# A change to a kernel

A Trainium2 kernel in raw Bass. Each change is traced through the code before it is run; then its result is given, and at the end why.

## The inputs

From the reference program:

~~~python
D_MODEL = 1024
BATCH = 1
SEQ = 512
DEPTH = 1
CHUNK = 64
EPS = 1e-6
POOL_WINDOWS = (2, 4, 8, 16)
POOL_WIDTH = D_MODEL
POOL_GROUP = POOL_WIDTH // len(POOL_WINDOWS)
LRU_WIDTH = D_MODEL
LRU_BLOCKS = 16
LRU_BLOCK = LRU_WIDTH // LRU_BLOCKS
CONV_WIDTH = 4
LRU_C = 8.0
SB_HEADS = 8
SB_HEAD_DIM = 128
SB_WIDTH = SB_HEADS * SB_HEAD_DIM
Q_BLOCK = 128
N_BRANCH = 3
IN_COLS = POOL_WIDTH + LRU_WIDTH + 3 * SB_WIDTH + N_BRANCH * D_MODEL
D_FF = ((8 * D_MODEL + 3 * 256 - 1) // (3 * 256)) * 256
DEPTH_2 = 2
ROPE_THETA = 10000.0
NORM_EPS = 1e-6
F32 = jnp.float32
SSM_HEAD_DIM = 64
SSM_HEADS = D_MODEL // SSM_HEAD_DIM
SSM_INNER = SSM_HEADS * SSM_HEAD_DIM
SSM_STATE = 128
SSM_GROUPS = 2
SSM_CONV_CH = SSM_INNER + 2 * SSM_GROUPS * SSM_STATE
DIFF_HEAD_DIM = 64
DIFF_HEADS = D_MODEL // (2 * DIFF_HEAD_DIM)
DIFF_WIDTH = DIFF_HEADS * 2 * DIFF_HEAD_DIM
EVEN_SIZES = (SSM_INNER, SSM_CONV_CH, SSM_HEADS, DIFF_WIDTH, DIFF_WIDTH, DIFF_WIDTH)
S5_WIDTH = D_MODEL // 2
def setup_inputs(seed=0):
    out = dict(first_inputs(seed))
    for name, value in second_inputs(seed + 1).items():
        if name != "x":
            out[name + "_2"] = value
    return out
def setup_inputs(seed=0):
    import zlib
    import numpy as np
    out = dict(_drawn_inputs(seed))
    spreads = {}
    factors = {'norm_mix': 2.905,
     'b_gate': 8.0,
     'b_rg': 8.0,
     'b_ig': 8.0,
     'q_norm': 8.0,
     'k_norm': 8.0,
     'norm_ffn': 3.538,
     'norm_mix_2': 6.0,
     'ev_conv_b_2': 21.839,
     'ev_d_skip_2': 200.0,
     'ev_gate_norm_2': 32.447,
     'ev_subln_2': 36.679,
     'od_lam_re_2': 64.0,
     'od_lam_im_2': 42.28,
     'od_log_step_2': 49.848,
     'od_b_re_2': 60.496,
     'od_b_im_2': 56.696,
     'od_c_re_2': 59.36,
     'od_c_im_2': 57.288,
     'od_d_skip_2': 49.288,
     'od_b_glu_2': 200.0,
     'od_q_norm_2': 47.436,
     'od_kv_norm_2': 47.797,
     'norm_ffn_2': 7.887,
     'norm_final_2': 191.746}
    for name, (base, spread) in spreads.items():
        noise = np.random.default_rng([zlib.crc32(name.encode()), seed]).standard_normal(out[name].shape)
        drawn = base * np.exp(spread * noise) if base else spread * noise
        out[name] = jnp.asarray(drawn.astype(out[name].dtype))
    for name, factor in factors.items():
        out[name] = (out[name] * factor).astype(out[name].dtype)
    return out
~~~

## The kernel

This version passes the check below. Parts that the changes do not touch are left out, as marked.

~~~python
from contextlib import ExitStack
from itertools import chain
import numpy as np
import concourse.bass as bass
from concourse import mybir
F32 = mybir.dt.float32
F32R = mybir.dt.float32r
I32 = mybir.dt.int32
ALU = mybir.AluOpType
ACT = mybir.ActivationFunctionType
AX = mybir.AxisListType
P = 128
S = 512
# ... lines 14 to 24 left out
STAGE = {
# ... lines 26 to 45 left out
def tiles_of(name, first=0, end=None):
    return [(name, t) for t in range(first, STAGE[name][0] if end is None else end)]
# ... lines 48 to 50 left out
ORDER = (
    tiles_of("qk_a") + tiles_of("v_a") + tiles_of("qk_b") + tiles_of("v_b")
    + tiles_of("pool_in") + [tile for t in range(8) for tile in (("lru_in", t), ("pool_mix", t))]
    + gated_order(0) + gated_order(1) + gated_order(2)
    + tiles_of("out1") + tiles_of("up1") + tiles_of("down1")
    + tiles_of("xbc", 0, 2) + tiles_of("dt") + tiles_of("xbc", 2) + tiles_of("z")
# ... lines 57 to 63 stand in the diff
USE = {}
PSIZE, PSTART = [], []
# ... lines 66 to 83 left out
def last_panel(name, t=-1):
    return PARTS[name, t % STAGE[name][0]][-1][0]
def uses_through(bank, name):
    return max(u + 1 for (n, _), uses in USE.items() if n == name for b, u in uses if b == bank)
# ... lines 88 to 100 left out
TAPS = 4
CH = S // TAPS
LATE = [("lam_re", 16), ("lam_im", 16), ("log_step", 16), ("b_re", 256), ("b_im", 256), ("c_re", 256),
        ("c_im", 256), ("time", CH), ("skip", 512)]
LCOL = {}
_at = 0
for _name, _n in LATE:
    LCOL[_name] = (_at, _n)
    _at += _n
NL = _at
# ... lines 111 to 173 left out
        self.eng, self.sem, self.count = eng, sem, 0
# ... lines 175 to 178 left out
def run(fill, n):
    for _ in range(n):
        if next(fill, fill) is fill:
            return
def steps_done(items, pattern, steps):
    ends, at = [], 0
    for s in range(steps):
        at += pattern[s % len(pattern)]
        ends.append(at)
    done, at = {}, 0
    for tile, n in items:
        at += n
        s = 0
        while s < steps and ends[s] < at:
            s += 1
        done.setdefault(s, []).append(tile)
    return done
def build(nc, xt, weights, vectors, late, consts, masks, w_gates, positions, out):
    ctx = ExitStack()
    with ctx:
        def sb(name, shape, dt=F32):
            return ctx.enter_context(nc.sbuf_tensor(name, shape, dt))
        def sem(name):
            return ctx.enter_context(nc.semaphore(name))
# ... lines 203 to 215 left out
        cols = sb("cols", [P, 24])
        RT = cols[:, 0:4]
# ... lines 218 to 222 left out
        H = nc.alloc_sbuf_tensor_at("H", [P, 2, KT, S], F32R, offset=at_h)
# ... lines 224 to 227 left out
        ps = ctx.enter_context(nc.psum_tensor("ps", [P, 8, S], F32))
# ... lines 229 to 231 left out
        def con(name, rows=slice(0, P)):
            at, n = CCOL[name]
            return C_[rows, at:at + n]
# ... lines 235 to 249 left out
        def rounded(at, n=S):
# ... lines 251 to 256 left out
        HX = (lambda k: H[:, 0, k, :]), (lambda k: H[:, 1, k, :])
# ... lines 258 to 312 left out
        UU = area(5120, 16, CH)
        DIRECT = area(7168, 16, TAPS, 32)
        BW_AT = 9216
        BW = area(BW_AT, 2, 16, P)
        CW = area(13312, 2, 16, P)
        C0 = area(17408, 2, 16, 32)
# ... lines 319 to 326 left out
        LATE_ = area(22528, NL)
# ... lines 328 to 333 left out
        KC = (lambda k: rounded(21504 + S * k)), (lambda k: rounded(S * (7 + k)))
# ... lines 335 to 339 left out
        def four(t):
            return t.rearrange("p (q k) -> p q k", q=4)
# ... lines 342 to 350 left out
        S5H = [[h_tile(10 + 2 * i), h_tile(11 + 2 * i)] for i in range(2)]
# ... lines 352 to 358 stand in the diff
            at = LCOL[name][0] + i
            return LATE_[:, at:at + n]
        DTN = small[:, 64:128].rearrange("p (t h) -> p t h", t=ST)
        CN = small[:, 128:192].rearrange("p (t h) -> p t h", t=ST)
# ... lines 363 to 370 left out
        bank_free = [sem(f"bank_free{i}") for i in range(5)]
# ... lines 372 to 400 left out
        s_par, s_parx = sem("params_a"), sem("params_b")
# ... lines 402 to 411 stand in the diff
            sem("s5_zeroed"))
        s_s5b, s_s5c, s_tapped, s_direct, s_h2 = (
            sem("b_spread"), sem("c_spread"), sem("taps_ready"), sem("direct_ready"), sem("states_ready"))
# ... lines 415 to 421 stand in the diff
            return ap.bitcast(F32R)
        FILL_A = [(tile, 8) for tile in tiles_of("qk_b")] + [(tile, 16) for tile in tiles_of("v_b")]
        PATTERN_A = (6,) * 11 + (7, 7, 6, 5, 5)
        DONE_A = steps_done(FILL_A, PATTERN_A, 16)
        FILL_B = ([(tile, 8) for tile in tiles_of("pool_in")]
                  + [item for t in range(8) for item in ((("lru_in", t), 8), (("pool_mix", t), 2))])
        PATTERN_B = (9,) * 16
        DONE_B = steps_done(FILL_B, PATTERN_B, 16)
        def dqkv_items(p):
            name = f"dqk{p}"
            return [((name, 0), 8), ((name, 1), 8), (("rot", 4 * p), 1), ((name, 2), 8), (("rot", 4 * p + 1), 1),
                    ((name, 3), 8), (("rot", 4 * p + 2), 1), (("part", p), 12), (("rot", 4 * p + 3), 1),
# ... lines 434 to 448 stand in the diff
                if p >= NS:
                    sp.wait_ge(gemm_done, p - NS + 1)
# ... lines 451 to 469 left out
        def _(pool):
# ... lines 471 to 481 left out
            pool.wait_ge(gemm_done, last_panel("down2") + 1)
# ... lines 483 to 487 left out
        def _(pe):
            mm_ = nc.tensor.matmul
            def units(tile, x, arrive=None):
                (bank, use), = USE[tile]
                kt = PARTS[tile][-1][1] + PARTS[tile][-1][2]
                if use:
                    pe.wait_ge(bank_free[bank], use)
                for p, k0, n in PARTS[tile]:
                    pe.wait_ge(w_ready[p % NS], p // NS + 1)
                    for k in range(k0, k0 + n):
                        if arrive:
                            pe.wait_ge(arrive[0], arrive[1] + k + 1)
                        c = slice(P * (k - k0), P * (k - k0) + P)
                        wh, wl, xh, xl = w_hi[:, p % NS, c], w_lo[:, p % NS, c], r(x[0](k)), r(x[1](k))
                        mm_(ps[:, bank, :], r(wh), xh, start=(k == 0), stop=False)
                        mm_(ps[:, bank, :], r(wh), xl, start=False, stop=False)
                        mm = mm_(ps[:, bank, :], r(wl), xh, start=False, stop=(k == kt - 1))
                        if k == k0 + n - 1:
                            mm.then_inc(gemm_done, 1)
                        yield
            def token_units(tile, x):
                kt = PARTS[tile][-1][1] + PARTS[tile][-1][2]
                for bank, use in USE[tile]:
                    if use:
                        pe.wait_ge(bank_free[bank], use)
                for q in range(ST):
                    o = ps[:, USE[tile][q // 2][0], 256 * (q % 2):256 * (q % 2) + 256]
                    for p, k0, n in PARTS[tile]:
                        pe.wait_ge(w_ready[p % NS], p // NS + 1)
                        for k in range(k0, k0 + n):
                            c = slice(256 * (k - k0), 256 * (k - k0) + 256)
                            wh, wl = w_hi[:, p % NS, c], w_lo[:, p % NS, c]
                            xh, xl = r(x[0](k)[:, P * q:P * q + P]), r(x[1](k)[:, P * q:P * q + P])
                            mm_(o, xh, r(wh), start=(k == 0), stop=False)
                            mm_(o, xh, r(wl), start=False, stop=False)
                            mm = mm_(o, xl, r(wh), start=False, stop=(k == kt - 1))
                            if q == ST - 1 and k == k0 + n - 1:
                                mm.then_inc(gemm_done, 1)
                            if k % 2:
                                yield
            def tile(name, t, x, arrive=None):
                for _ in units((name, t), x, arrive):
                    pass
# ... lines 531 to 538 left out
            def norm_spread(n, bank=7, rt=RT):
                pe.wait_ge(s_rt, NORM[n] + 1)
                if NORM[n]:
                    pe.wait_ge(s_rr, NORM[n])
                for b in range(ST):
                    mm = mm_(ps[:, bank, P * b:P * b + P], rt[:, b:b + 1].to_broadcast([P, P]), con("ident"),
                             start=True, stop=True)
                mm.then_inc(s_nspread, 1)
# ... lines 547 to 582 left out
            def logits(c):
                n, j = c // 4, 3 - c % 4
                if c < 2:
                    pe.wait_ge(bank_free[2 + c], uses_through(2 + c, "v_a"))
# ... lines 587 to 598 left out
            def attend(half, fill, pattern):
# ... lines 600 to 604 left out
                for c in range(first, end):
# ... lines 606 to 619 left out
                    mm_(bank[:, 0:P], mask("ident"), mask("big_keep"), start=False, stop=True).then_inc(s_aft, 1)
# ... lines 621 to 725 left out
            def rotate(i):
# ... lines 727 to 730 left out
                mm_(ps[:, 2, :], con("rot64"), QD[p][:, n, :], start=True, stop=True).then_inc(s_rot, 1)
# ... lines 732 to 760 left out
            for b in (2, 3):
                pe.wait_ge(bank_free[b], uses_through(b, "z"))
# ... lines 763 to 781 left out
            def scores(c):
# ... lines 783 to 786 left out
                if c >= 1:
                    pe.wait_ge(s_ex, 2 * c)
# ... lines 789 to 792 left out
                for a in range(2):
                    mm_(ps[:, 4 + a, P * i:w], mask("ident"), mask("neg_chunk"), start=False, stop=True
                        ).then_inc(s_sc, 1)
            def value_sums(head):
                pe.wait_ge(s_pt, 4 * head + 4)
                pe.wait_ge(s_vd, head // 2 + 1)
                if head:
                    pe.wait_ge(s_yb, head)
# ... lines 801 to 805 left out
                mm.then_inc(s_dv, 1)
            def square_sum(head):
                pe.wait_ge(s_osq, head + 1)
                pe.wait_ge(s_og, head + 1)
                for b in range(ST):
                    mm = mm_(ps[:, 7, b:b + 1], T[:, 0, P * b:P * b + P], con("ones")[:, 0:1], start=True, stop=True)
                mm.then_inc(s_os, 1)
            def root_spread(head):
                pe.wait_ge(s_or, head + 1)
# ... lines 815 to 817 left out
                mm.then_inc(s_osp, 1)
            def attend_diff(fill):
                scores(0)
                for c in range(32):
# ... lines 822 to 827 left out
                    pe.wait_ge(s_pn, c + 1)
                    if c:
                        pe.wait_ge(s_pt, c)
# ... lines 831 to 833 left out
                    mm.then_inc(s_tr, 1)
# ... lines 835 to 851 left out
            run(fill, 3)
            root_spread(7)
            run(fill, 1000)
            together("out2b", (0, 1), YB, (s_yb, 0))
            for t in range(2, 8):
                tile("out2b", t, YB)
# ... lines 858 to 872 stand in the diff
                if b >= 2:
                    pe.wait_ge(s_s5w, b - 1)
                for q in range(4):
                    n = 4 * b + q
                    mm = nc.tensor.transpose(ps[:, 5 - b % 2, P * q:P * q + P], BW[:, n // 16, n % 16, :], con("ident"))
                mm.then_inc(s_s5t, 1)
            def regroup_in(m):
                pe.wait_ge(s_od, 7 + m)
                if m == 1:
                    pe.wait_ge(s_rr, NORM["ckv"] + 1)
                if m >= 2:
                    pe.wait_ge(s_gs, m - 1)
                for q in range(4):
                    for i in range(TAPS):
                        mm = mm_(ps[32 * i:32 * i + 32, 6 + m % 2, CH * q:CH * q + CH],
# ... lines 888 to 913 stand in the diff
                pe.wait_ge(s_gs, s + 1)
                for c in range(2):
                    for q in range(4):
                        mm = mm_(ps[:, S5_BANKS[s % 2] + c, CH * q:CH * q + CH], BW[:, c, 4 * s + q, :],
                                 UU[:, 4 * s + q, :], start=True, stop=True)
# ... lines 919 to 934 stand in the diff
                    pe.wait_ge(s_rotf, 16 + i)
                    pe.wait_ge(s_qc, 16 + i)
                else:
                    pe.wait_ge(s_od, 6)
                    pe.wait_ge(bank_free[3], uses_through(3, "od_in"))
                mm_(ps[:, 3, :], con("rot32"), QR[:, i - 1, :] if i else OD[:, 9, :], start=True, stop=True
                    ).then_inc(s_rot, 1)
            def regroup(m):
                pe.wait_ge(s_gelu, m + 1)
                if m:
                    pe.wait_ge(s_gs, 4 + m)
                else:
                    pe.wait_ge(s_rotf, 16 + 3)
                for i in range(TAPS):
                    for q in range(4):
# ... lines 950 to 960 stand in the diff
            regroup_in(3)
            rotate_mla(0)
            tile("uq", 1, QC)
            pe.wait_ge(s_gs, 4)
            inputs_of(1)
            tile("uq", 2, QC)
            rotate_mla(1)
            tile("uq", 3, QC)
            rotate_mla(2)
            tile("uq", 4, QC)
            tile("uq", 5, QC)
            pe.wait_ge(s_s5c, 2)
# ... lines 973 to 987 stand in the diff
                pair, i = divmod(s, 4)
                w = P * i + P
# ... lines 990 to 999 stand in the diff
                for a in range(2):
                    h = 2 * pair + a
                    rows = slice(32 * (h % 4), 32 * (h % 4) + 32)
                    mm_(ps[:, banks[a], 0:w], QR[rows, h // 4, P * i:P * i + P], OD[rows, 9, 0:w], start=False, stop=False)
                for a in range(2):
                    mm_(ps[:, banks[a], P * i:w], mask("ident"), mask("neg_chunk"), start=False, stop=True
# ... lines 1006 to 1011 stand in the diff
                        mm = mm_(ps[64 * a:64 * a + 64, 3, P * kb:S], VM[:, kb, 64 * h:64 * h + 64],
# ... lines 1013 to 1020 stand in the diff
                for t in range(8):
# ... lines 1022 to 1039 stand in the diff
                    pe.wait_ge(s_pt, 32 + s)
                if i == 2:
                    if pair:
                        pe.wait_ge(s_og, 8 + pair)
                    else:
                        pe.wait_ge(s_gs, 8)
                for a in range(2):
                    bank, at = turned_bank(s, a)
                    for kb in range(i + 1):
                        mm = nc.tensor.transpose(ps[:, bank, at + P * kb:at + P * kb + P],
                                                 T[:, 2 * (s % 2) + a, P * kb:P * kb + P], con("ident"))
# ... lines 1051 to 1056 stand in the diff
            run(fill, 1000)
            mla_values(3)
# ... lines 1059 to 1065 left out
        def _(act):
# ... lines 1067 to 1069 left out
            def hi_to(end):
                for p in range(state["hi"], min(end, PANELS)):
                    act.wait_ge(w_loaded[p % NS], 16 * (p // NS + 1))
                    nc.scalar.copy(w_hi[:, p % NS, 0:PSIZE[p]], w_raw[:, p % NS, 0:PSIZE[p]]
                                   ).then_inc(w_hi_ready[p % NS], 1)
                state["hi"] = max(state["hi"], end)
            def finished(name, t):
                hi_to(last_panel(name, t) + 4)
                act.wait_ge(gemm_done, last_panel(name, t) + 1)
# ... lines 1079 to 1085 left out
            def root(n, bank=6):
                act.wait_ge(s_ncol, NORM[n] + 1)
                A_(ROOT, ps[:, bank, 0:4], ACT.Sqrt, bias=con("eps"), scale=1.0 / NORMS[NORM[n]][2]).then_inc(s_root, 1)
# ... lines 1089 to 1104 left out
            A_(small[:, 8:16], small[:, 0:8], ACT.Exp, scale=-1.0).then_inc(s_small, 1)
            act.wait_ge(s_con, 16)
            def copy_qk(half, t):
# ... lines 1108 to 1112 left out
                nc.scalar.copy(QK[half][t], ps[:, bank, :]).then_inc(bank_free[bank], 1)
            def head_roots(g):
                act.wait_ge(s_hnq, g + 1)
                link(A_(HM[g % 2], HM[g % 2], ACT.Ln, bias=con("eps"), scale=1.0 / P))
                A_(HM[g % 2], HM[g % 2], ACT.Exp, scale=-0.5).then_inc(s_hnrms, 1)
            def copy_rows(tile, dst, ready, rms=True):
                for q in range(ST):
                    bank = USE[tile][q // 2][0]
                    link(A_(dst(q), ps[:, bank, 256 * (q % 2):256 * (q % 2) + 256], ACT.Copy,
                            scale=RT[:, q:q + 1] if rms else 1.0))
                    if q % 2:
                        act.sem_inc(bank_free[bank], 1)
# ... lines 1125 to 1138 left out
            def log_terms(c):
# ... lines 1140 to 1145 left out
                A_(t, t, ACT.Ln, bias=1.0).then_inc(s_l, 1)
            def attend(half, beside):
# ... lines 1148 to 1150 left out
                for c in range(first, end):
# ... lines 1152 to 1159 left out
                    A_(WT[:, TRIK[j]:TRIK[j] + w], T[:, 2 + c % 2, 0:w], ACT.Exp).then_inc(s_w, 1)
# ... lines 1161 to 1182 left out
            def gate_sigmoid(i, t):
# ... lines 1184 to 1186 left out
                A_(T[:, q, :], T[:, q, :], ACT.Sigmoid, bias=vec("b_gate", 8 * i + t)).then_inc(s_sig, 1)
                hi_to(last_panel(f"gate{i}", t) + 5)
            def lru_acts(j):
# ... lines 1190 to 1203 left out
                for t, q in pair:
                    A_(T[:, 2 + q, :], T[:, 2 + q, :], ACT.Sqrt, scale=-1.0).then_inc(s_lsq, 1)
# ... lines 1206 to 1238 left out
            A_(DT[1][0:80], DT[1][0:80], ACT.Exp, scale=-1.0).then_inc(s_dt1, 1)
# ... lines 1240 to 1248 left out
            for t in range(8):
# ... lines 1250 to 1253 left out
                if t == 3:
                    act.wait_ge(s_ang, 1)
                    link(A_(SIN, ANG, ACT.Sin))
                    A_(COS, ANG, ACT.Sin, scale=0.5).then_inc(s_sin, 1)
# ... lines 1258 to 1261 left out
            def copy_dqkv(tile):
                name, t = tile
                if name in ("rot", "part", "spread"):
# ... lines 1265 to 1270 stand in the diff
                    return
                p = int(name[-1])
                finished(name, t)
                if name == f"dqk{p}":
                    bank = USE[tile][0][0]
                    link(nc.scalar.copy(QD[p][:, t, :], ps[:, bank, :]))
                    act.sem_inc(bank_free[bank], 1)
# ... lines 1278 to 1281 left out
            for s in range(32):
# ... lines 1283 to 1286 left out
                for a in range(2):
                    act.wait_ge(s_seg, 2 * s + a + 1)
                    A_(T[:, 2 * (s % 2) + a, 0:w], ps[:, 4 + a, 0:w], ACT.Exp,
                       bias=CN[:, i, 2 * pair + a:2 * pair + a + 1]).then_inc(s_e, 1)
# ... lines 1291 to 1300 left out
            def exponentials(c):
                w = P * (c % 4) + P
                act.wait_ge(s_mx, c + 1)
                if c >= 2:
                    act.wait_ge(s_tr, c - 1)
                for a in range(2):
                    b = 50 + 4 * (c % 2) + a
                    link(A_(EX[:, 2 * (c % 2) + a, 0:w], ps[:, 4 + a, 0:w], ACT.Exp,
                            scale=0.125, bias=small[:, b:b + 1], accum_out=small[:, b + 2:b + 3]))
                    act.sem_inc(s_ex, 1)
            def head_squares(head):
                act.wait_ge(s_dv, head + 1)
                if head:
                    act.wait_ge(s_os, head)
                link(A_(T[:, 0, :], ps[:, 7, :], ACT.Square))
                act.sem_inc(s_osq, 1)
                if head:
                    act.wait_ge(s_yb, head)
                link(nc.scalar.copy(T[:, 1, :], ps[:, 7, :]))
# ... lines 1320 to 1326 stand in the diff
                for tile in DONE_DIFF.get(c - 1, []):
# ... lines 1328 to 1330 left out
                act.wait_ge(s_tr, c + 1)
                if head >= 2 and i == 0:
                    act.wait_ge(s_dv, head - 1)
                nc.scalar.copy(PTD[:, head % 2, 0:i + 1, P * i:P * i + P],
                               ps[:, 6, 0:P * i + P].rearrange("p (k q) -> p k q", q=P)).then_inc(s_pt, 1)
# ... lines 1336 to 1343 left out
            act.dma_start(LATE_, late).then_inc(s_late, 16)
# ... lines 1345 to 1357 left out
            def sines(s):
# ... lines 1359 to 1363 left out
                A_(cs, cs, ACT.Identity, scale=-2.0, bias=con("ones")[:, 0:1]).then_inc(s_tabx, 1)
# ... lines 1365 to 1373 left out
            spread.then_inc(s_s5c, 1)
# ... lines 1375 to 1382 left out
            spread.then_inc(s_s5c, 1)
            hi_to(last_panel("od_in", 2) + 4)
            act.wait_ge(s_s5c, 2)
            def turns(s):
                for t in range(4 * s, 4 * s + 4):
                    turn = A_(TURNS[s][:, CH * (t % 4):CH * (t % 4) + CH], lvec("time", 0, CH), ACT.Copy,
                              scale=s5[:, 2, t:t + 1])
                turn.then_inc(s_turn, 1)
# ... lines 1391 to 1393 left out
            def copy_in(m):
                act.wait_ge(s_regrouped, m + 1)
                nc.scalar.copy(UU[:, 4 * m:4 * m + 4, :], four(ps[:, 6 + m % 2, :])).then_inc(s_gs, 1)
            def square_od(n, k, t):
                act.wait_ge(s_od, t + 1)
# ... lines 1399 to 1432 stand in the diff
            copy_in(2)
            def latent(name, t):
                bank = USE[name, t][0][0]
                finished(name, t)
                dst = KN[:, t, :] if name == "uk" else QR[:, t, :] if t < 2 else QN[:, t - 2, :]
                link(nc.scalar.copy(dst, ps[:, bank, :]))
# ... lines 1439 to 1448 stand in the diff
            def values(i):
                finished("uv", i)
                copy_rows(("uv", i), lambda q: VM[:, q, 256 * i:256 * i + 256], s_vm, False)
            act.wait_ge(gemm_done, last_panel("od_in") + 1)
            sines(2)
            latent("uq", 0)
            copy_in(3)
            latent("uq", 1)
            sines(3)
# ... lines 1458 to 1473 stand in the diff
                if s >= 2:
                    act.wait_ge(s_tr, 32 + s - 1)
                for a in range(2):
                    b = 50 + 4 * (s % 2) + a
                    link(A_(T[:, 2 * (s % 2) + a, 0:w], ps[:, score_banks(s)[a], 0:w], ACT.Exp, scale=96.0 ** -0.5,
                            bias=small[:, b:b + 1], accum_out=small[:, b + 2:b + 3]))
                    act.sem_inc(s_ex, 1)
# ... lines 1481 to 1486 stand in the diff
                        if t >= 2:
                            act.wait_ge(s_yc, t - 1)
                        link(A_(SG[t % 2], ps[:, bank, :], ACT.Tanh, scale=0.5, bias=HALF_B[:, t:t + 1]))
# ... lines 1490 to 1505 stand in the diff
                for a in range(2):
# ... lines 1507 to 1509 left out
                copied.then_inc(s_pt, 1)
# ... lines 1511 to 1515 left out
        def _(dve):
            link = Link(dve, v_own)
            v = nc.vector
            def done(name, t):
                dve.wait_ge(gemm_done, last_panel(name, t) + 1)
# ... lines 1521 to 1546 left out
            def scaled_out(name, t, dst):
# ... lines 1548 to 1550 left out
                dve.sem_inc(bank_free[bank], 1)
            def add_to_x(name, n, gain):
                for t in range(8):
# ... lines 1554 to 1556 left out
                    dve.sem_inc(bank_free[bank], 1)
# ... lines 1558 to 1620 left out
            def keep(c):
# ... lines 1622 to 1633 left out
                v.tensor_tensor(sp_[:, 0:P], sp_[:, 0:P], con("causal01"), ALU.mult).then_inc(s_sp, 1)
# ... lines 1635 to 1685 left out
            def mixed(t):
# ... lines 1687 to 1689 left out
                dve.sem_inc(bank_free[bank], 1)
# ... lines 1691 to 1727 left out
            def gate_product(i, t):
# ... lines 1729 to 1734 left out
                dve.sem_inc(bank_free[bank], 1)
# ... lines 1736 to 1806 left out
            dve.sem_inc(bank_free[bank_of("dt", 0)], 1)
# ... lines 1808 to 1918 left out
            ropes(DONE_SSM.get(31, []) + DONE_SSM.get(32, []))
            split_y(7)
            def maxima(c):
                w = P * (c % 4) + P
                b = 50 + 4 * (c % 2)
                for a in range(2):
# ... lines 1925 to 1934 stand in the diff
                                            ALU.mult, ALU.mult))
                split(YB, head, T[:, 3, :], s_yb)
            def add_gated(t):
# ... lines 1938 to 1940 left out
                dve.sem_inc(bank_free[bank], 1)
# ... lines 1942 to 1953 left out
            for c in range(32):
# ... lines 1955 to 1958 left out
                dve.wait_ge(s_ex, 2 * c + 2)
                link(v.reciprocal(small[:, b + 2:b + 4], small[:, b + 2:b + 4]))
                link(v.tensor_tensor(small[:, b + 3:b + 4], small[:, b + 3:b + 4], small[:, 62:63], ALU.mult))
                link(v.tensor_scalar(e1, e1, small[:, b + 2:b + 3], None, ALU.mult))
                v.scalar_tensor_tensor(e1, e2, small[:, b + 3:b + 4], e1, ALU.mult, ALU.add).then_inc(s_pn, 1)
# ... lines 1964 to 1976 stand in the diff
            delta, dre, phi, sn, cs, are, aim, t0, t1, den, cre, cim = [s5[:, i] for i in range(12)]
# ... lines 1978 to 2070 left out
            dve.sem_inc(s_s5b, 1)
# ... lines 2072 to 2075 left out
            dve.wait_ge(s_tapped, 1)
# ... lines 2077 to 2114 left out
            def rope_mla(i):
# ... lines 2116 to 2119 left out
                dve.sem_inc(s_rotf, 1)
                link(v.tensor_tensor(x, x, COSM, ALU.mult))
# ... lines 2122 to 2127 stand in the diff
                dve.wait_ge(s_bu, s + 1)
                link(v.tensor_tensor(x_re, b_re, cs_, ALU.mult))
                link(v.tensor_tensor(tmp, b_im, sn_, ALU.mult))
                link(v.tensor_tensor(x_re, x_re, tmp, ALU.add))
                link(v.tensor_tensor(x_im, b_im, cs_, ALU.mult))
# ... lines 2133 to 2143 stand in the diff
                link(v.tensor_tensor(h_re, g_re, cs_, ALU.mult))
                link(v.tensor_tensor(tmp, g_im, sn_, ALU.mult))
                link(v.tensor_tensor(h_re, h_re, tmp, ALU.subtract))
                link(v.tensor_tensor(h_im, g_re, sn_, ALU.mult))
                link(v.tensor_tensor(tmp, g_im, cs_, ALU.mult))
                link(v.tensor_tensor(h_im, h_im, tmp, ALU.add))
                dve.sem_inc(s_h2, 1)
            def split_gelu(m):
                dve.wait_ge(s_gs, 4 + m + 1)
                scaled(YG, m, GS[:, m, :], 2.0, s_yg)
            recurrence(0)
            rope_mla(0)
            rope_mla(1)
# ... lines 2157 to 2162 stand in the diff
                    dve.wait_ge(s_sc, 64 + 2 * s + a + 1)
                    link(v.tensor_reduce(small[:, b + a:b + a + 1], ps[:, score_banks(s)[a], 0:P * (s % 4) + P],
                                         AX.X, ALU.max))
                v.tensor_scalar(small[:, b:b + 2], small[:, b:b + 2], -96.0 ** -0.5, None, ALU.mult).then_inc(s_mx, 1)
            def mla_tile(pair):
                dve.wait_ge(s_dv, 8 + pair + 1)
                split(YD, pair, ps[:, 3, :], s_ym)
                dve.sem_inc(s_og, 1)
# ... lines 2171 to 2174 left out
            def add_s5(t):
                done("out3a", t)
                bank = bank_of("out3a", t)
                link(v.tensor_tensor(X[:, t, :], X[:, t, :], ps[:, bank, :], ALU.add))
                dve.sem_inc(bank_free[bank], 1)
            def beside_mla(s):
                for name, t in DONE_MLA.get(s - 2, []):
                    if name == "glu":
                        glu_out(t)
                for name, t in DONE_MLA.get(s - 1, []):
                    if name == "out3a":
# ... lines 2186 to 2194 stand in the diff
                b = 50 + 4 * (s % 2)
                dve.wait_ge(s_ex, 64 + 2 * s + 2)
                link(v.reciprocal(small[:, b + 2:b + 4], small[:, b + 2:b + 4]))
                for a in range(2):
# ... lines 2199 to 2211 stand in the diff
            ffn(3, "final", None)
            rms("final")
# ... lines 2214 to 2217 left out
def pack(inputs):
# ... lines 2219 to 2222 left out
    def padded(w, heads, width, at, to=P):
# ... lines 2224 to 2227 left out
    uq = f["od_w_uq_2"][0].reshape(384, 8, 96)
    uq_nope, uq_rope = uq[:, :, :64].reshape(384, 512), uq[:, :, 64:].reshape(384, 256)
    ukv = f["od_w_ukv_2"][0].reshape(256, 8, 128)
    uk = np.ascontiguousarray(ukv[:, :, :64]).reshape(256, 512)
    uv = np.ascontiguousarray(ukv[:, :, 64:]).reshape(256, 512)
# ... lines 2233 to 2258 left out
    for name, t in ORDER:
        cols = STAGE[name][2]
# ... lines 2261 to 2267 left out
        for at in (0, 32, 64):
# ... lines 2269 to 2289 left out
    skip = np.zeros((P, 16, 32), np.float32)
# ... lines 2291 to 2324 left out
~~~

## The check

Each version is built for the chip and then run in the instruction-level simulator with its race detector on. The run must end, and the outputs must be finite and agree with the reference within bounds. A version can fail by a data race, a semaphore race, a deadlock, NaN or inf, wrong values, a read of memory that it has not written, or a refusal by the build. The simulator fills memory that was never written with NaN and refuses most reads of bytes that still belong to an earlier tile.

## Change 1, to the kernel above

~~~diff
--- before.py
+++ after.py
@@ -57,7 +57,8 @@
     + tiles_of("dqk0") + tiles_of("dv0") + tiles_of("dqk1") + tiles_of("dv1")
     + tiles_of("dqk2") + tiles_of("dv2") + tiles_of("dqk3") + tiles_of("dv3")
     + tiles_of("out2a") + tiles_of("out2b") + tiles_of("up2") + tiles_of("down2")
-    + tiles_of("od_in") + tiles_of("uq") + tiles_of("uk") + tiles_of("uv") + tiles_of("glu")
+    + tiles_of("od_in") + tiles_of("uq") + tiles_of("uk", 0, 2) + tiles_of("uv", 0, 1) + tiles_of("uk", 2)
+    + tiles_of("uv", 1) + tiles_of("glu")
     + tiles_of("out3a") + tiles_of("out3b") + tiles_of("up3") + tiles_of("down3")
 )
 PARTS = {}
@@ -352,7 +353,7 @@
         S5T = [h_tile(14), h_tile(15)]
         S5_BANKS = (4, 6)
         def score_banks(s):
-            return (0, 1) if s == 1 else ((4, 5), (2, 7))[s % 2]
+            return ((4, 5), (2, 7))[s % 2]
         def probs_mla(pair, a):
             return H32[:, pair % 2, 4 * a:4 * a + 4, :]
         def lvec(name, i=0, n=1):
@@ -402,10 +403,10 @@
         s_ang, s_sin = sem("angles_ready"), sem("sines_ready")
         s_qc, s_vd, s_rot, s_rotf, s_roped = (sem("qk_copied"), sem("v_copied"), sem("rotated"), sem("rotated_read"),
                                               sem("roped"))
-        s_sc, s_mx, s_ex, s_pn, s_tr, s_pt, s_dv, s_osq, s_os, s_orms, s_or, s_osp, s_og, s_yb = (
+        s_sc, s_mx, s_ex, s_pn, s_tr, s_pt, s_dv, s_osq, s_os, s_or, s_osp, s_og, s_yb = (
             sem("scores_ready"), sem("max_ready"), sem("exp_ready"), sem("probs_ready"), sem("probs_turned"),
-            sem("probs_copied"), sem("dv_ready"), sem("o_squares"), sem("o_sum"), sem("o_rms"),
-            sem("o_reciprocal"), sem("o_spread"), sem("o_copied"), sem("y_diff_ready"))
+            sem("probs_copied"), sem("dv_ready"), sem("o_squares"), sem("o_sum"),
+            sem("o_rms"), sem("o_spread"), sem("o_copied"), sem("y_diff_ready"))
         s_s5p, s_s5a, s_s5t, s_s5w, s_bu, s_buf, s_tab, s_tabx, s_ys, s_s5z = (
             sem("s5_params"), sem("s5_params_act"), sem("s5_turned"), sem("s5_in_weights"), sem("bu_ready"),
             sem("bu_read"), sem("table_angles"), sem("tables_ready"), sem("s5_out_ready"),
@@ -415,7 +416,7 @@
         s_yc = sem("y_s5_ready")
         s_turn, s_gelu, s_regrouped, s_gs = sem("turns_ready"), sem("gelu_ready"), sem("s5_regrouped"), sem("s5_copied")
         s_yg, s_gsig, s_ym, s_mq = sem("glu_in_ready"), sem("glu_gate_ready"), sem("y_odd_ready"), sem("latents_ready")
-        s_vm = sem("v_mla_ready")
+        s_vm, s_kn = sem("v_mla_ready"), sem("k_mla_ready")
         s_fin, s_out = sem("final_ready"), sem("out_stored")
         block = ctx.enter_context(nc.Block())
         def r(ap):
@@ -434,15 +435,16 @@
                     ((f"dv{p}", 0), 4)]
         SSM_FILL = (3, 3, 3, 4)
         DONE_SSM = steps_done(dqkv_items(0) + dqkv_items(1), SSM_FILL, 32)
-        DIFF_FILL = (5,)
+        DIFF_FILL = (12,) + (4, 5, 5, 5) * 7 + (5, 5, 5)
         _items = dqkv_items(2)
         _items.insert(1, (("cols", 0), 0))
         _items.insert(3, (("spread", 0), 0))
         DONE_DIFF = steps_done(_items + dqkv_items(3) + [(tile, 8) for tile in tiles_of("out2a")], DIFF_FILL, 32)
-        MLA_FILL = (0, 0, 0, 4, 4, 4, 4, 0, 4, 4, 4, 4, 4, 4, 4, 4)
+        MLA_FILL = (2, 2, 2, 2, 3, 4, 4, 4, 4, 4, 4, 4, 4, 4, 4, 5)
+        DONE_MLA = steps_done([(("uk", 2), 2), (("uk", 3), 2), (("uv", 1), 4)]
+                              + [(tile, 4) for tile in tiles_of("glu") + tiles_of("out3a")], MLA_FILL, 16)
         def turned_bank(s, a):
             return (6, 256 * a) if s % 4 < 2 else ((6, 3)[a], 0)
-        DONE_MLA = steps_done([(tile, 4) for tile in tiles_of("glu") + tiles_of("out3a")], MLA_FILL, 16)
         @block.sync
         def _(sp):
             def panel(p):
@@ -858,15 +860,23 @@
             ffn(2)
             together("od_in", (0, 1), HX, (s_h, H_BASE["mix3"]))
             norm_cols("mix3")
-            pe.wait_ge(s_s5b, 1)
-            pe.wait_ge(s_s5c, 1)
-            skip = LCOL["skip"][0]
-            mm_(ps[:, 4, :], con("ident", slice(96, 128)), LATE_[96:128, skip:skip + S], start=True, stop=False)
-            for t in range(16):
-                for c in range(2):
-                    mm = mm_(ps[:, 4, 32 * t:32 * t + 32], BW[:, c, t, :], C0[:, c, t, :], start=False,
-                             stop=(t == 15 and c == 1))
-            mm.then_inc(s_tapped, 1)
+            tile("od_in", 2, HX)
+            norm_spread("mix3")
+            def tap_products():
+                pe.wait_ge(s_s5b, 1)
+                pe.wait_ge(s_s5c, 1)
+                skip = LCOL["skip"][0]
+                mm_(ps[:, 4, :], con("ident", slice(96, 128)), LATE_[96:128, skip:skip + S], start=True, stop=False)
+                for t in range(16):
+                    for c in range(2):
+                        mm = mm_(ps[:, 4, 32 * t:32 * t + 32], BW[:, c, t, :], C0[:, c, t, :], start=False,
+                                 stop=(t == 15 and c == 1))
+                    if t == 15:
+                        mm.then_inc(s_tapped, 1)
+                    if t % 2:
+                        yield
+            for _ in zip(units(("od_in", 3), HX), tap_products()):
+                pass
             def turn_b(b):
                 if b == 1:
                     pe.wait_ge(s_direct, 1)
@@ -888,26 +898,25 @@
                                  con("ident")[:, 32 * q:32 * q + 32],
                                  OD[:, m, :].rearrange("p (k i) -> p i k", i=TAPS)[:, i, :], start=True, stop=True)
                 mm.then_inc(s_regrouped, 1)
-            tile("od_in", 2, HX)
-            norm_spread("mix3")
             turn_b(0)
-            tile("od_in", 3, HX)
+            tile("od_in", 4, HX)
             turn_b(1)
             turn_b(2)
             norm_cols("cq")
-            tile("od_in", 4, HX)
+            tile("od_in", 5, HX)
             turn_b(3)
             turn_b(4)
             norm_spread("cq")
-            tile("od_in", 5, HX)
+            tile("od_in", 6, HX)
             turn_b(5)
             turn_b(6)
-            tile("od_in", 6, HX)
+            tile("od_in", 7, HX)
             turn_b(7)
             norm_cols("ckv")
-            tile("od_in", 7, HX)
+            tile("od_in", 8, HX)
             norm_spread("ckv")
             regroup_in(0)
+            regroup_in(1)
             def inputs_of(s):
                 if s >= 2:
                     pe.wait_ge(s_buf, s - 1)
@@ -919,16 +928,19 @@
                 mm.then_inc(s_bu, 1)
             def outputs_of(s):
                 h_re, h_im = S5H[s % 2]
-                if s:
+                bank = 2 if s < 3 else 3
+                if s == 3:
+                    pe.wait_ge(s_gs, 4 + 3)
+                elif s:
                     pe.wait_ge(s_gelu, s)
                 else:
                     pe.wait_ge(bank_free[2], uses_through(2, "od_in"))
                 pe.wait_ge(s_h2, s + 1)
                 for q in range(4):
                     t, at = 4 * s + q, CH * q
-                    mm_(ps[:, 2, at:at + CH], DIRECT[:, t].rearrange("p i c -> p (i c)"), UU[:, t, :], start=True, stop=False)
-                    mm_(ps[:, 2, at + 1:at + CH], CW[:, 0, t, :], h_re[:, at:at + CH - 1], start=False, stop=False)
-                    mm = mm_(ps[:, 2, at + 1:at + CH], CW[:, 1, t, :], h_im[:, at:at + CH - 1], start=False, stop=True)
+                    mm_(ps[:, bank, at:at + CH], DIRECT[:, t].rearrange("p i c -> p (i c)"), UU[:, t, :], start=True, stop=False)
+                    mm_(ps[:, bank, at + 1:at + CH], CW[:, 0, t, :], h_re[:, at:at + CH - 1], start=False, stop=False)
+                    mm = mm_(ps[:, bank, at + 1:at + CH], CW[:, 1, t, :], h_im[:, at:at + CH - 1], start=False, stop=True)
                 mm.then_inc(s_ys, 1)
             def rotate_mla(i):
                 if i:
@@ -950,11 +962,9 @@
                         mm = mm_(ps[32 * q:32 * q + 32, 3, CH * i:CH * i + CH], con("ident")[:, 32 * i:32 * i + 32],
                                  UU[:, 4 * m + q, :], start=True, stop=True)
                 mm.then_inc(s_regrouped, 1)
-            tile("od_in", 8, HX)
-            regroup_in(1)
+            tile("od_in", 9, HX)
             pe.wait_ge(s_s5w, 8)
             inputs_of(0)
-            tile("od_in", 9, HX)
             regroup_in(2)
             pe.wait_ge(s_mq, 3)
             tile("uq", 0, QC)
@@ -973,15 +983,13 @@
             outputs_of(0)
             inputs_of(2)
             pe.wait_ge(s_mq, 5)
-            for t in range(4):
-                tile("uk", t, KC)
+            tile("uk", 0, KC)
+            tile("uk", 1, KC)
+            for _ in token_units(("uv", 0), KC):
+                pass
             outputs_of(1)
             inputs_of(3)
-            for _ in token_units(("uv", 0), KC):
-                pass
             regroup(0)
-            for _ in token_units(("uv", 1), KC):
-                pass
             outputs_of(2)
             regroup(1)
             def mla_scores(s):
@@ -990,10 +998,13 @@
                 banks = score_banks(s)
                 if s >= 2:
                     pe.wait_ge(s_ex, 64 + 2 * s - 2)
+                if s % 4 == 0:
+                    pe.wait_ge(s_kn, pair + 1)
                 if s == 0:
                     pe.wait_ge(s_buf, 3)
-                if s == 3:
-                    pe.wait_ge(s_gelu, 4)
+                if s == 1:
+                    pe.wait_ge(s_buf, 4)
+                    pe.wait_ge(s_gelu, 3)
                 for a in range(2):
                     rows = slice(64 * a, 64 * a + 64)
                     mm_(ps[:, banks[a], 0:w], QN[rows, pair, P * i:P * i + P], KN[rows, pair, 0:w], start=True, stop=False)
@@ -1006,6 +1017,7 @@
                         ).then_inc(s_sc, 1)
             def mla_values(pair):
                 pe.wait_ge(s_pt, 32 + 4 * pair + 4)
+                pe.wait_ge(s_vm, 1 + pair // 2)
                 for kb in range(4):
                     for a in range(2):
                         h = 2 * pair + a
@@ -1013,8 +1025,10 @@
                                  probs_mla(pair, a)[:, kb, P * kb:S], start=(kb == 0), stop=(kb == 3))
                 mm.then_inc(s_dv, 1)
             def fill_mla():
+                for t in (2, 3):
+                    yield from units(("uk", t), KC)
+                yield from token_units(("uv", 1), KC)
                 pe.wait_ge(s_yg, 4)
-                pe.wait_ge(s_ex, 64 + 4)
                 for t in range(4):
                     yield from units(("glu", t), YG)
                 pe.wait_ge(s_yc, 4)
@@ -1022,18 +1036,15 @@
                     yield from units(("out3a", t), YC)
             fill = fill_mla()
             pe.wait_ge(s_roped, 16 + 3)
-            pe.wait_ge(s_vm, 2)
             mla_scores(0)
-            for b in range(2):
-                pe.wait_ge(bank_free[b], uses_through(b, "uv"))
             mla_scores(1)
-            outputs_of(3)
-            regroup(2)
             for s in range(16):
                 pair, i = divmod(s, 4)
                 n = MLA_FILL[s]
                 run(fill, n // 2)
-                if s == 0:
+                if s == 1:
+                    outputs_of(3)
+                if s == 2:
                     regroup(3)
                 pe.wait_ge(s_pn, 32 + s + 1)
                 if s:
@@ -1051,6 +1062,8 @@
                 mm.then_inc(s_tr, 1)
                 if s + 2 < 16:
                     mla_scores(s + 2)
+                if s == 0:
+                    regroup(2)
                 run(fill, n - n // 2)
                 if i == 0 and pair:
                     mla_values(pair - 1)
@@ -1265,6 +1278,7 @@
                     return
                 if name == "cols":
                     root("gate", 7)
+                    nc.scalar.preload_act_table_set("natural_log_exp_and_others")
                     return
                 if name == "out2a":
                     hi_to(last_panel(name, t) + 5)
@@ -1320,7 +1334,8 @@
                 act.sem_inc(s_og, 1)
             def head_root(head):
                 act.wait_ge(s_os, head + 1)
-                A_(cols[:, 12:16], ps[:, 7, 0:4], ACT.Sqrt, bias=con("eps"), scale=1.0 / P).then_inc(s_orms, 1)
+                link(A_(cols[:, 12:16], ps[:, 7, 0:4], ACT.Ln, bias=con("eps"), scale=1.0 / P))
+                A_(cols[:, 12:16], cols[:, 12:16], ACT.Exp, scale=-0.5).then_inc(s_or, 1)
             exponentials(0)
             for c in range(32):
                 head, i = c // 4, c % 4
@@ -1399,34 +1414,33 @@
                 square(n, k, OD[:, 4 + t, :])
             turns(0)
             turns(1)
+            hi_to(last_panel("od_in", 3) + 4)
+            for k in range(3):
+                square_od("cq", k, k)
             copy_b(0)
-            hi_to(last_panel("od_in", 3) + 4)
-            square_od("cq", 0, 0)
-            square_od("cq", 1, 1)
-            square_od("cq", 2, 2)
+            turns(2)
+            hi_to(last_panel("od_in", 4) + 4)
             copy_b(1)
             copy_b(2)
-            hi_to(last_panel("od_in", 4) + 4)
-            turns(2)
+            root("cq")
             turns(3)
-            root("cq")
+            square_od("ckv", 0, 3)
+            hi_to(last_panel("od_in", 5) + 4)
             copy_b(3)
             copy_b(4)
-            square_od("ckv", 0, 3)
-            hi_to(last_panel("od_in", 5) + 4)
             square_od("ckv", 1, 4)
+            hi_to(last_panel("od_in", 6) + 4)
             copy_b(5)
             copy_b(6)
-            hi_to(last_panel("od_in", 6) + 4)
+            hi_to(last_panel("od_in", 7) + 4)
             copy_b(7)
             root("ckv")
             act.wait_ge(s_ang, 2)
             link(A_(SINM, ANGM, ACT.Sin))
             A_(COSM, ANGM, ACT.Sin, scale=0.5).then_inc(s_sin, 1)
             sines(0)
-            hi_to(last_panel("od_in", 7) + 4)
+            hi_to(last_panel("od_in", 8) + 4)
             copy_in(0)
-            hi_to(last_panel("od_in", 8) + 4)
             copy_in(1)
             sines(1)
             hi_to(last_panel("od_in") + 5)
@@ -1439,10 +1453,12 @@
                 act.sem_inc(bank_free[bank], 1)
                 if name == "uq" and t < 2:
                     act.sem_inc(s_qc, 1)
+                if name == "uk":
+                    act.sem_inc(s_kn, 1)
                 hi_to(last_panel(name, t) + 5)
             def gelu(s):
                 act.wait_ge(s_ys, s + 1)
-                A_(UU[:, 4 * s:4 * s + 4, :], four(ps[:, 2, :]), ACT.Gelu_apprx_tanh).then_inc(s_gelu, 1)
+                A_(UU[:, 4 * s:4 * s + 4, :], four(ps[:, 2 if s < 3 else 3, :]), ACT.Gelu_apprx_tanh).then_inc(s_gelu, 1)
             def halve(m):
                 act.wait_ge(s_regrouped, 4 + m + 1)
                 A_(in_time(GS[:, m, :]), by_tap(ps[:, 3, :]), ACT.Copy, scale=0.5).then_inc(s_gs, 1)
@@ -1458,16 +1474,15 @@
             for t in range(2, 6):
                 latent("uq", t)
             gelu(0)
-            for t in range(4):
-                latent("uk", t)
+            latent("uk", 0)
+            latent("uk", 1)
+            values(0)
             gelu(1)
-            values(0)
             halve(0)
-            values(1)
             gelu(2)
             halve(1)
             nc.scalar.preload_act_table_set("exp_and_others")
-            hi_to(last_panel("uv") + 5)
+            hi_to(last_panel("uv", 0) + 5)
             def mla_exponentials(s):
                 w = P * (s % 4) + P
                 act.wait_ge(s_mx, 32 + s + 1)
@@ -1481,6 +1496,10 @@
             def beside_mla(s):
                 for name, t in DONE_MLA.get(s, []):
                     hi_to(last_panel(name, t) + 5)
+                    if name == "uk":
+                        latent(name, t)
+                    if name == "uv":
+                        values(t)
                     if name == "glu":
                         bank = USE[name, t][0][0]
                         finished(name, t)
@@ -1490,16 +1509,17 @@
                         act.sem_inc(bank_free[bank], 1)
                         act.sem_inc(s_gsig, 1)
             mla_exponentials(0)
-            mla_exponentials(1)
-            gelu(3)
-            halve(2)
-            halve(3)
-            nc.scalar.preload_act_table_set("exp_and_others")
             for s in range(16):
                 pair, i = divmod(s, 4)
                 beside_mla(s - 1)
-                if 1 <= s < 15:
+                if s < 15:
                     mla_exponentials(s + 1)
+                if s == 1:
+                    halve(2)
+                    gelu(3)
+                    nc.scalar.preload_act_table_set("exp_and_others")
+                if s == 2:
+                    halve(3)
                 act.wait_ge(s_tr, 32 + s + 1)
                 if pair >= 2 and i == 0:
                     act.wait_ge(s_dv, 8 + pair - 1)
@@ -1925,10 +1945,6 @@
                     dve.wait_ge(s_sc, 2 * c + a + 1)
                     link(v.tensor_reduce(small[:, b + a:b + a + 1], ps[:, 4 + a, 0:w], AX.X, ALU.max))
                 v.tensor_scalar(small[:, b:b + 2], small[:, b:b + 2], -0.125, None, ALU.mult).then_inc(s_mx, 1)
-            def head_recip(head):
-                dve.wait_ge(s_orms, head + 1)
-                link(v.reciprocal(cols[:, 12:16], cols[:, 12:16]))
-                dve.sem_inc(s_or, 1)
             def head_out(head):
                 dve.wait_ge(s_osp, head + 1)
                 link(v.scalar_tensor_tensor(T[:, 3, :], T[:, 1, :], small[:, 63:64], ps[:, 7, :],
@@ -1964,13 +1980,10 @@
                 beside_diff(c - 1)
                 if c < 31:
                     maxima(c + 1)
-                if i == 1 and head:
-                    head_recip(head - 1)
                 if i == 3 and head:
                     head_out(head - 1)
             beside_diff(31)
             dve.wait_ge(s_pn, 32)
-            head_recip(7)
             head_out(7)
             beside_diff(32)
             add_to_x("out2b", "ffn2", lambda k: ("norm_ffn_2", k))
@@ -2122,6 +2135,9 @@
                 link(v.tensor_tensor(x, x, tmp, ALU.add))
                 dve.sem_inc(s_roped, 1)
             def recurrence(s):
+                for _ in recurrence_parts(s):
+                    pass
+            def recurrence_parts(s):
                 (sn_, cs_), (x_re, x_im), (g_re, g_im), tmp = SINES[s], S5X, S5G, S5T[0]
                 b_re, b_im = ps[:, S5_BANKS[s % 2], :], ps[:, S5_BANKS[s % 2] + 1, :]
                 dve.wait_ge(s_tabx, s + 1)
@@ -2133,11 +2149,13 @@
                 link(v.tensor_tensor(tmp, b_re, sn_, ALU.mult))
                 dve.sem_inc(s_buf, 1)
                 link(v.tensor_tensor(x_im, x_im, tmp, ALU.subtract))
+                yield
                 for q in range(4):
                     at = slice(CH * q, CH * q + CH)
                     radius = power[14][:, 4 * s + q:4 * s + q + 1].to_broadcast([P, CH])
                     v.tensor_tensor_scan(g_re[:, at], radius, x_re[:, at], 0.0, ALU.mult, ALU.add)
                     link(v.tensor_tensor_scan(g_im[:, at], radius, x_im[:, at], 0.0, ALU.mult, ALU.add))
+                yield
                 h_re, h_im = S5H[s % 2]
                 if s >= 2:
                     dve.wait_ge(s_ys, s - 1)
@@ -2157,6 +2175,8 @@
             recurrence(1)
             rope_mla(2)
             recurrence(2)
+            last = recurrence_parts(3)
+            run(last, 1)
             def mla_maxima(s):
                 b = 50 + 4 * (s % 2)
                 for a in range(2):
@@ -2186,9 +2206,7 @@
                         add_s5(t)
             mla_maxima(0)
             mla_maxima(1)
-            recurrence(3)
-            split_gelu(0)
-            split_gelu(1)
+            run(last, 1)
             for s in range(16):
                 pair, i = divmod(s, 4)
                 w = P * i + P
@@ -2199,13 +2217,20 @@
                     t = T[:, 2 * (s % 2) + a, 0:w]
                     scaled_p = v.tensor_scalar(t, t, small[:, b + 2 + a:b + 3 + a], None, ALU.mult)
                 scaled_p.then_inc(s_pn, 1)
-                if s < 2:
-                    split_gelu(2 + s)
+                if s == 2:
+                    split_gelu(2)
+                if s == 3:
+                    split_gelu(3)
                 beside_mla(s)
                 if i == 1 and pair:
                     mla_tile(pair - 1)
                 if s + 2 < 16:
                     mla_maxima(s + 2)
+                if s == 0:
+                    run(last, 1)
+                if s == 1:
+                    split_gelu(0)
+                    split_gelu(1)
             beside_mla(16)
             mla_tile(3)
             add_to_x("out3b", "ffn3", lambda k: ("norm_ffn_2", 8 + k))
~~~

### Trace

1. Inventory, in the diff's order.
   - `ORDER`: uk 0-1, uv 0, uk 2-3, uv 1, so panels and `USE` counts move.
   - `score_banks`: s=1 moves from banks (0,1) to (2,7).
   - `s_orms` is dropped; `s_or` now comes from ACT; `s_kn` is new.
   - `DIFF_FILL` and `MLA_FILL` change, and `DONE_MLA` now holds uk 2, uk 3 and uv 1.
   - PE: `tap_products` is zipped with od_in 3, od_in tiles shift, and `regroup_in(1)` moves up. `outputs_of(3)` uses bank 3. `mla_scores` gets new waits and `mla_values` waits on `s_vm`. `fill_mla` is longer, and `outputs_of(3)`, `regroup(2)` and `regroup(3)` enter the loop.
   - ACT: table preload, Ln/Exp head root, reordered squares and copies, `s_kn` increments, and gelu(3)/halve(2)/halve(3) in the loop.
   - DVE: `head_recip` is removed, `recurrence_parts(3)` is split in three, and the `split_gelu` calls move.

2. Zipped taps. `units(("od_in", 3), HX)` yields once per k, 8 times. `tap_products` yields on odd t, also 8 times, and `s_tapped` is raised before its eighth yield. The ninth pull ends `units`, so every tap product has been emitted. Bank 4 is written here and by `turn_b` (bank `5 - b % 2`). od_in's own banks are in left-out lines.

3. `DIFF_FILL` sums to 12 + 7·19 + 15 = 160 over 32 entries, matching the former 32·5. Ends run 12, 16, 21, 26, 31, 35. "cols" ends at 8 (step 0). "spread" ends at 16 and is pulled with unit 17 at c=2. Formerly cols was step 1 and spread was pulled at c=3, so the two-step gap stays. rot 8 is unit 17 at c=2 and follows the ACT copy of dqk2 tile 0, made in iteration 1. Nothing stalls in the printed part.

4. Head root. ACT writes `cols[:, 12:16]` by Ln through `link`, then by Exp with scale -0.5, and raises `s_or`. `root_spread` waits `s_or >= head + 1`. The producer changed from DVE to ACT and the count is still one per head. No `s_orms` wait remains, since `head_recip` and both its calls are gone.

5. Banks 2 and 7 for scores(1). Could `inputs_of(3)` (banks 6, 7) still be unread? `pe.wait_ge(s_buf, 4)` closes that; the first `run(last, 1)` on DVE emits that increment before its first yield. Bank 2 was last read by gelu(2), closed by `pe.wait_ge(s_gelu, 3)`. Banks 4 and 5 for scores(0) are closed by `s_buf` 3.

6. Bank 3 in the first trips.
   - PE, end of s=0: regroup(2) waits `s_gs` 6 (4 copy_in, halve 0, halve 1).
   - ACT s=1: halve(2) waits `s_regrouped` 7 and raises `s_gs` to 7.
   - PE s=1: outputs_of(3) waits `s_gs` 7 and `s_h2` 4. The latter is raised by the third `run(last, 1)` at the end of DVE's s=0, after maxima(2), whose scores PE issued before regroup(2).
   - gelu(3) follows, then PE s=2 regroup(3) waits `s_gelu` 4. ACT s=2 halve(3) gives `s_gs` 8, which the i == 2 transposes wait for.
   
   This chain moves forward.

7. Keys and values. `s_kn >= pair + 1` at scores(0), (4), (8) and (12) covers `KN[rows, pair]`. uk 2 ends at fill unit 2 and uk 3 at unit 4, and latent runs in ACT iterations 1 and 2. `mla_values` waits `1 + pair // 2`; heads 0-3 sit in uv 0's 256 columns per tile. Whether YG, written at DVE s=1, overlays KC, still read by uv 1, lies in left-out lines.

8. Does the longer fill still place each stage after its input? Units: uk has K=256, so 2 each. uv over `token_units` gives 4 (four q, one odd k). glu has K=512, so 4 each, and out3a 4 each. The total is 2+2+4+16+32 = 56, and `MLA_FILL` sums to 8+3+40+5 = 56. glu is units 9-24; out3a begins at unit 25.
   Cumulative ends, s=0 on: 2, 4, 6, 8, 11, 15, 19, 23, 27, 31...
   `pe.wait_ge(s_yg, 4)` comes with unit 9 at PE s=4. split_gelu(3) is at DVE s=3 after `s_gs` 8, so that one is reachable.

9. The next wait in the generator is `pe.wait_ge(s_yc, 4)`, emitted with unit 25. After s=7, 23 units are out. At s=8, n=4, so `run(fill, n // 2)` pulls two: unit 24 (the last of glu 3), then the `s_yc` wait and unit 25. This happens in the first half, before `pe.wait_ge(s_pn, 32 + s + 1)`, the s=8 transposes and mla_scores(10).

10. Who raises `s_yc` to 4? ACT waits `s_yc >= t - 1` before reusing `SG[t % 2]`, so it counts one per glu_out; that body is left out. glu 3 ends at unit 24. `steps_done` tests `ends[7]` = 23 < 24, so its step is 8.
    - ACT handles it in `beside_mla(s - 1)` with s=9. ACT must first finish s=8, which waits `s_tr >= 41`, the PE transposes of s=8. PE has not issued them.
    - DVE calls glu_out(3) from `DONE_MLA.get(s - 2)`, so in `beside_mla(10)`. That follows `s_ex >= 86`, hence exponentials(10), hence maxima(10), hence mla_scores(10), issued by PE only after the s=8 transposes.
    
    Both paths come back to PE, which is held at `s_yc`.

11. Could the former schedule hide the same cycle? Its ends were 0, 0, 0, 4, 8, 12, 16, 16, 20. glu 3 had step 6, ACT took it at iteration 7, and DVE called glu_out(3) at s=8. DVE's s=8 needed only scores(8), issued by PE at s=6. The zero at s=7 left the needed distance. The new list puts glu 3's last unit and out3a's first unit in the same half step, so that distance is gone.

12. Can anything release PE? The Trainium skill's TensorE page lets only weight loads be pulled ahead of matmuls; matmuls stay in program order, and the transposes sit behind the queued wait. While PE is held at s=8, `s_yc` can reach at most 2. Nothing timing-dependent enters.

13. Weighing. A race over unseen areas (YG against KC) is possible but has no printed support. The cycle in steps 9 and 10 rests on printed waits and exact counts and holds on every schedule. The forecast is a hang in the MLA loop: PE at s=8 on `s_yc >= 4`, ACT on `s_tr >= 41`, and DVE behind them.

Verdict before the run: it deadlocks (chance of passing: 4 in 100).

### Result

The version deadlocked.

~~~text
DeadlockException: Deadlock detected!
simulate(): machine quiescent with 18 timeline(s) still parked — deadlock:
  core 0 I-12693: parked on SemWait { wait: SyncWait { sync_type: semaphore, id: 236, ant_name: Some("y_s5_ready"), wait_mode: sem_ge_imm, wait_value: Some(4), wait_reg: None }, receive_overhead_ns: 12 }
  core 0 I-17408: parked on SemWait { wait: SyncWait { sync_type: semaphore, id: 212, ant_name: Some("probs_turned"), wait_mode: sem_ge_imm, wait_value: Some(41), wait_reg: None }, receive_overhead_ns: 4 }
  core 0 I-1891: parked on SemWait { wait: SyncWait { sync_type: semaphore, id: 115, ant_name: Some("w_hi_ready0"), wait_mode: sem_ge_imm, wait_value: Some(67), wait_reg: None }, receive_overhead_ns: 35 }
[cut]
~~~

## Trying a fix

Steps 9 to 11 found it: `y_s5_ready` parked at 4 is PE's `s_yc` wait, and `probs_turned` parked at 41 is ACT at s=8. The new `MLA_FILL` set it off. `w_hi_ready0` at 67 is likely downstream; the message is cut. A repair must restore the two-step distance.

~~~diff
--- before.py
+++ after.py
@@ -441,5 +441,5 @@
         _items.insert(3, (("spread", 0), 0))
         DONE_DIFF = steps_done(_items + dqkv_items(3) + [(tile, 8) for tile in tiles_of("out2a")], DIFF_FILL, 32)
-        MLA_FILL = (2, 2, 2, 2, 3, 4, 4, 4, 4, 4, 4, 4, 4, 4, 4, 5)
+        MLA_FILL = (2, 2, 2, 2, 5, 5, 6, 0, 4, 4, 4, 4, 4, 4, 4, 4)
         DONE_MLA = steps_done([(("uk", 2), 2), (("uk", 3), 2), (("uv", 1), 4)]
                               + [(tile, 4) for tile in tiles_of("glu") + tiles_of("out3a")], MLA_FILL, 16)
~~~

The list still sums to 56. Unit 24 falls in step 6, so `glu_out(3)` runs at DVE s=8, which needs only scores(8) from PE s=6; unit 25 comes at s=8. The glu tiles end in steps 4, 5, 6 and 6, after `s_yg` and with the `SG` reuse waits reachable. The denser glu steps may meet left-out panel limits, and a race over left-out areas may show. A pass is likely. Chance of passing: 82 in 100.

The patched version passed the check.

The run confirms that the new list alone ends the hang; the patched version was not run on a chip. It cures the fault and gives up the fill at s=7. "needs only scores(8) from PE s=6" is false: `mla_maxima(9)`, at the end of DVE's s=7, also needs scores(9) from PE s=7. "must restore the two-step distance" is too strong: by the printed waits, unit 25 in the second half of s=7 would do, with unit 24 left in step 6.

## Why change 1 failed

The rule comes from the code: each engine's stream is in order, so waits that form a cycle hold on every schedule. Before the change, the zero at s=7 kept the first out3a unit behind the scores that DVE needed to reach `glu_out(3)`. A chip would hang too, since the TensorE page lets only weight loads pass earlier matmuls.

The trace in hindsight. Steps 9 and 10 decided it. Step 11 is false in "DVE's s=8 needed only scores(8), issued by PE at s=6": `mla_maxima(9)` at the end of DVE's s=7 also needs scores(9), issued by PE at s=7. The comparison survives. Step 1 is false in listing `regroup(3)` among the calls that enter the loop: it was already there at s=0 and only moves to s=2. Nothing later rests on that. The increments inside `glu_out` are left out and were inferred; the message agrees. The doubt of step 7, YG over KC, rested on left-out lines. The patched version keeps uv 1 ending at unit 8 in s=3 and the same `split_gelu` places, and it passed with the race detector on.

To carry over. When a fill schedule for one engine is retuned, find the unit that carries each embedded wait and check that the other engines can reach the work that raises the awaited count without anything that the waiting engine issues after that wait.
